# A change to a kernel

A Trainium2 kernel in Tile. Each change is traced through the code before it is run; then its result is given, and at the end why.

## The reference

~~~python
import numpy as np
def setup_inputs():
    batch, m, k, n = 16, 512, 512, 512
    return {
        "a": np.random.randn(batch, k, m).astype(np.float32),
        "b": np.random.randn(batch, n, k).astype(np.float32),
    }
def reference(a: np.ndarray, b: np.ndarray) -> np.ndarray:
    return np.matmul(a.transpose(0, 2, 1), b.transpose(0, 2, 1)).astype(np.float32)
import numpy as _np_drawn
_drawn = setup_inputs
def setup_inputs():
    _np_drawn.random.seed(27415084)
    return _drawn()
~~~

## The kernel

This version passes the check below.

~~~python
from contextlib import ExitStack
import concourse.bass as bass
import concourse.tile as tile
from concourse import bass_utils, mybir
from concourse.masks import make_identity
from concourse._compat import with_exitstack
@with_exitstack
def kernel_body(
    ctx: ExitStack,
    tc: tile.TileContext,
    a: bass.AP,
    b: bass.AP,
    out: bass.AP,
):
    nc = tc.nc
    P = 128
    B, K, M = a.shape
    _, N, _ = b.shape
    KO = K // P
    MO = M // P
    NO = N // P
    f32 = mybir.dt.float32
    cdt = mybir.dt.bfloat16
    a_v = a.rearrange("b (ki ko) m -> b ki ko m", ko=KO)
    b_v = b.rearrange("b (ni no) k -> b ni no k", no=NO)
    out_v = out.rearrange("b (mi mo) n -> b mi mo n", mo=MO)
    const = ctx.enter_context(tc.tile_pool(name="const", bufs=1))
    identity = const.tile([P, P], f32)
    make_identity(nc, identity)
    a_pool = ctx.enter_context(tc.tile_pool(name="a_pool", bufs=5))
    b_pool = ctx.enter_context(tc.tile_pool(name="b_pool", bufs=5))
    ac_pool = ctx.enter_context(tc.tile_pool(name="ac_pool", bufs=3))
    bt_pool = ctx.enter_context(tc.tile_pool(name="bt_pool", bufs=3))
    o_pool = ctx.enter_context(tc.tile_pool(name="o_pool", bufs=6))
    psum_t = ctx.enter_context(tc.tile_pool(name="psum_t", bufs=4, space=bass.MemoryType.PSUM))
    psum_o = ctx.enter_context(tc.tile_pool(name="psum_o", bufs=4, space=bass.MemoryType.PSUM))
    LAG = 3
    o_tiles = {}
    for i in range(B):
        b_sb = b_pool.tile([P, NO, K], f32)
        nc.sync.dma_start(b_sb, b_v[i])
        a_sb = a_pool.tile([P, KO, M], f32)
        nc.sync.dma_start(a_sb, a_v[i])
        a_bf = ac_pool.tile([P, KO, M], cdt)
        for rk in range(KO):
            nc.scalar.copy(a_bf[:, rk, :], a_sb[:, rk, :])
        a_br = a_bf.rearrange("p rk (pm rm) -> p rk rm pm", rm=MO)
        b_sr = b_sb.rearrange("p no (pk rk) -> p no rk pk", rk=KO)
        bt_sb = bt_pool.tile([P, KO, N], cdt)
        bt_w = bt_sb.rearrange("p rk (ni no) -> p rk no ni", no=NO)
        for rk in range(KO):
            bt_ps = psum_t.tile([P, NO, P], f32)
            for no in range(NO):
                nc.tensor.transpose(bt_ps[:, no, :], b_sr[:, no, rk, :], identity)
            nc.vector.tensor_copy(bt_w[:, rk, :, :], bt_ps)
        o_sb = o_pool.tile([P, MO, N], f32)
        o_tiles[i] = o_sb
        for rm in range(MO):
            o_ps = psum_o.tile([P, N], f32)
            for rk in range(KO):
                nc.tensor.matmul(
                    o_ps,
                    a_br[:, rk, rm, :],
                    bt_sb[:, rk, :],
                    start=(rk == 0),
                    stop=(rk == KO - 1),
                )
            if rm % 2 == 0:
                nc.scalar.copy(o_sb[:, rm, :], o_ps)
            else:
                nc.vector.tensor_copy(o_sb[:, rm, :], o_ps)
        if i >= LAG:
            nc.sync.dma_start(out_v[i - LAG], o_tiles.pop(i - LAG))
    for j in range(B - LAG, B):
        nc.sync.dma_start(out_v[j], o_tiles.pop(j))
_INS = ['a', 'b']
_OUTS = [((16, 512, 512), 'float32')]
def kernel(**inputs):
    import numpy as _np
    import concourse.bacc as _bacc
    import concourse.tile as _tile
    from concourse import mybir as _mybir
    from concourse.bass_utils import run_bass_kernel_spmd as _run
    nc = _bacc.Bacc("TRN2", target_bir_lowering=False, num_devices=1)
    arrays, args = {}, []
    for name in _INS:
        a = _np.ascontiguousarray(inputs[name])
        if a.dtype.kind in "iu":
            a = a.astype(_np.int64)
        arrays[f"in_{name}_dram"] = a
        args.append(nc.dram_tensor(f"in_{name}_dram", a.shape, _mybir.dt.from_np(a.dtype), kind="ExternalInput").ap())
    for i, (shape, dtype) in enumerate(_OUTS):
        dt = _mybir.dt.from_np(_np.dtype(dtype))
        args.append(nc.dram_tensor(f"out_{i}_dram", shape, dt, kind="ExternalOutput").ap())
    with _tile.TileContext(nc) as tc:
        kernel_body(tc, *args)
    r = _run(nc, [arrays], core_ids=[0])
    got = tuple(r.results[0][f"out_{i}_dram"] for i in range(len(_OUTS)))
    return got[0]
~~~

## The check

Each version is built for the chip and then run in the instruction-level simulator with its race detector on. The run must end, and the outputs must be finite and agree with the reference within bounds. A version can fail by a data race, a semaphore race, a deadlock, NaN or inf, wrong values, a read of memory that it has not written, or a refusal by the build. The simulator fills memory that was never written with NaN and refuses most reads of bytes that still belong to an earlier tile. Tile gives a tile its slot at its first write; tiles of one tag take their slots in the order in which the code first writes them, while other ready work may be reordered; a deadlock over slots is found when the kernel is built. The race detector takes semaphore waits and drains, with what follows from them, as order. Queue order serves between TensorE's matmuls and transposes, except in the row-tile case below; on another engine it does not order a compute instruction's write after an earlier compute instruction's read, whatever the distance. It also counts as data races, when nothing orders them, two engines on one PSUM bank and 32-partition quadrant, reads included; two matmuls from different row tiles of one tiling mode into one bank and quadrant; and two Pool instructions in which different Q7 cores both read or both write the same 16 partitions, the cores being counted from each operand's start partition. A wait on an engine's compute instruction covers its earlier compute instructions. Most reads of SBUF or PSUM bytes last written under another tensor's name are refused, padding included.

## Change 1, to the kernel above

~~~diff
--- before.py
+++ after.py
@@ -17,62 +17,166 @@
     B, K, M = a.shape
     _, N, _ = b.shape
     KO = K // P
+    KJ = KO // 2
     MO = M // P
     NO = N // P
+    assert B % 2 == 0
     f32 = mybir.dt.float32
     cdt = mybir.dt.bfloat16
     a_v = a.rearrange("b (ki ko) m -> b ki ko m", ko=KO)
     b_v = b.rearrange("b (ni no) k -> b ni no k", no=NO)
     out_v = out.rearrange("b (mi mo) n -> b mi mo n", mo=MO)
-    const = ctx.enter_context(tc.tile_pool(name="const", bufs=1))
-    identity = const.tile([P, P], f32)
-    make_identity(nc, identity)
-    a_pool = ctx.enter_context(tc.tile_pool(name="a_pool", bufs=5))
-    b_pool = ctx.enter_context(tc.tile_pool(name="b_pool", bufs=5))
-    ac_pool = ctx.enter_context(tc.tile_pool(name="ac_pool", bufs=3))
-    bt_pool = ctx.enter_context(tc.tile_pool(name="bt_pool", bufs=3))
-    o_pool = ctx.enter_context(tc.tile_pool(name="o_pool", bufs=6))
-    psum_t = ctx.enter_context(tc.tile_pool(name="psum_t", bufs=4, space=bass.MemoryType.PSUM))
-    psum_o = ctx.enter_context(tc.tile_pool(name="psum_o", bufs=4, space=bass.MemoryType.PSUM))
-    LAG = 3
-    o_tiles = {}
-    for i in range(B):
-        b_sb = b_pool.tile([P, NO, K], f32)
-        nc.sync.dma_start(b_sb, b_v[i])
-        a_sb = a_pool.tile([P, KO, M], f32)
-        nc.sync.dma_start(a_sb, a_v[i])
-        a_bf = ac_pool.tile([P, KO, M], cdt)
-        for rk in range(KO):
-            nc.scalar.copy(a_bf[:, rk, :], a_sb[:, rk, :])
-        a_br = a_bf.rearrange("p rk (pm rm) -> p rk rm pm", rm=MO)
-        b_sr = b_sb.rearrange("p no (pk rk) -> p no rk pk", rk=KO)
-        bt_sb = bt_pool.tile([P, KO, N], cdt)
-        bt_w = bt_sb.rearrange("p rk (ni no) -> p rk no ni", no=NO)
-        for rk in range(KO):
-            bt_ps = psum_t.tile([P, NO, P], f32)
-            for no in range(NO):
-                nc.tensor.transpose(bt_ps[:, no, :], b_sr[:, no, rk, :], identity)
-            nc.vector.tensor_copy(bt_w[:, rk, :, :], bt_ps)
-        o_sb = o_pool.tile([P, MO, N], f32)
-        o_tiles[i] = o_sb
-        for rm in range(MO):
-            o_ps = psum_o.tile([P, N], f32)
-            for rk in range(KO):
-                nc.tensor.matmul(
-                    o_ps,
-                    a_br[:, rk, rm, :],
-                    bt_sb[:, rk, :],
-                    start=(rk == 0),
-                    stop=(rk == KO - 1),
-                )
-            if rm % 2 == 0:
-                nc.scalar.copy(o_sb[:, rm, :], o_ps)
-            else:
-                nc.vector.tensor_copy(o_sb[:, rm, :], o_ps)
-        if i >= LAG:
-            nc.sync.dma_start(out_v[i - LAG], o_tiles.pop(i - LAG))
-    for j in range(B - LAG, B):
-        nc.sync.dma_start(out_v[j], o_tiles.pop(j))
+    LOADS = 4
+    OUTS = 7
+    LAG = 5
+    with tc.tile_critical():
+        sb = lambda name, shape, dt: ctx.enter_context(nc.sbuf_tensor(name, shape, dt))
+        ps = lambda name, shape, dt: ctx.enter_context(nc.psum_tensor(name, shape, dt))
+        sem = lambda name: ctx.enter_context(nc.semaphore(name))
+        a_sb = [sb(f"a_sb{s}", [P, KO, M], f32) for s in range(LOADS)]
+        b_sb = [sb(f"b_sb{s}", [P, NO, K], f32) for s in range(LOADS)]
+        o_sb = [sb(f"o_sb{s}", [P, MO, N], f32) for s in range(OUTS)]
+        a_bf = [sb(f"a_bf{s}", [P, KO, M], cdt) for s in range(4)]
+        b_bf = [sb(f"b_bf{s}", [P, NO, K], cdt) for s in range(2)]
+        bt_sb = [sb(f"bt_sb{s}", [P, KJ, N], f32) for s in range(2)]
+        identity = sb("identity", [P, P], f32)
+        bt_ps = [ps(f"bt_ps{s}", [P, KJ, NO, P], f32) for s in range(2)]
+        o_ps = [ps(f"o_ps{s}", [P, N], f32) for s in range(MO)]
+        a_in = [sem(f"a_in{s}") for s in range(LOADS)]
+        b_in = [sem(f"b_in{s}") for s in range(LOADS)]
+        o_out = [sem(f"o_out{s}") for s in range(OUTS)]
+        turned = sem("turned")
+        summed = sem("summed")
+        id_go = sem("id_go")
+        bc_go = sem("bc_go")
+        bt_go = sem("bt_go")
+        ac_go = sem("ac_go")
+        oa_go = sem("oa_go")
+        od_go = sem("od_go")
+        def transposes(pe, x, y):
+            w = b_bf[x][:].bitcast(f32).rearrange("p no (pk j) -> p no j pk", j=KJ)
+            for j in range(KJ):
+                for no in range(NO):
+                    last = pe.transpose(bt_ps[y][:, j, no, :], w[:, no, j, :], identity[:])
+            last.then_inc(turned, 1)
+        def take(pe, s):
+            pe.wait_ge(s, 1).then_inc(s, -1)
+        def matmuls(pe, x, y, waits):
+            a_r = a_bf[x][:].rearrange("p rk (pm rm) -> p rk rm pm", rm=MO)
+            bt_h = bt_sb[y][:].bitcast(cdt).rearrange("p j (n h) -> p j h n", h=2)
+            for rm in range(MO):
+                waits(rm)
+                for rk in range(KO):
+                    last = pe.matmul(
+                        o_ps[rm][:],
+                        a_r[:, rk, rm, :],
+                        bt_h[:, rk // 2, rk % 2, :],
+                        start=(rk == 0),
+                        stop=(rk == KO - 1),
+                    )
+                last.then_inc(summed, 1)
+        with nc.Block() as block:
+            @block.sync
+            def _(sp):
+                for i in range(B + LAG):
+                    s, use = i % LOADS, i // LOADS
+                    if i < B:
+                        if use:
+                            sp.wait_ge(turned, i - LOADS + 1)
+                        sp.dma_start(b_sb[s][:], b_v[i]).then_inc(b_in[s], 16)
+                        if use:
+                            sp.wait_ge(summed, MO * (i - LOADS) + 1)
+                        sp.dma_start(a_sb[s][:], a_v[i]).then_inc(a_in[s], 16)
+                    j = i - LAG
+                    if j >= 0:
+                        if j + 1 < B:
+                            sp.wait_ge(summed, MO * (j + 2))
+                        else:
+                            sp.wait_ge(oa_go, 4)
+                            sp.wait_ge(od_go, 4)
+                        sp.dma_start(out_v[j], o_sb[j % OUTS][:]).then_inc(o_out[j % OUTS], 16)
+                for s in range(OUTS):
+                    sp.wait_ge(o_out[s], 16 * len(range(s, B, OUTS)))
+            @block.gpsimd
+            def _(pool):
+                pool.memset(identity[:], 0.0).then_inc(id_go, 1)
+                pool.wait_ge(id_go, 1)
+                pool.affine_select(
+                    out=identity[:],
+                    in_=identity[:],
+                    compare_op=mybir.AluOpType.not_equal,
+                    fill=1.0,
+                    base=0,
+                    pattern=[[-1, P]],
+                    channel_multiplier=1,
+                ).then_inc(id_go, 1)
+            @block.vector
+            def _(dve):
+                def cast(i):
+                    dve.wait_ge(b_in[i % LOADS], 16 * (i // LOADS + 1))
+                    dve.tensor_copy(b_bf[i % 2][:], b_sb[i % LOADS][:]).then_inc(bc_go, 1)
+                def turn(i):
+                    dve.wait_ge(turned, i + 1)
+                    dve.tensor_copy(
+                        bt_sb[i % 2][:].rearrange("p j (ni no) -> p j ni no", no=NO),
+                        bt_ps[i % 2][:].rearrange("p j no ni -> p j ni no"),
+                    ).then_inc(bt_go, 1)
+                cast(0)
+                cast(1)
+                turn(0)
+                for i in range(B):
+                    if i + 1 < B:
+                        turn(i + 1)
+                    if i >= OUTS:
+                        dve.wait_ge(o_out[i % OUTS], 16 * (i // OUTS))
+                    for rm in (1, 3):
+                        dve.wait_ge(summed, MO * i + rm + 1)
+                        dve.tensor_copy(o_sb[i % OUTS][:, rm, :], o_ps[rm][:]).then_inc(od_go, 1)
+                        if rm == 1 and i + 2 < B:
+                            cast(i + 2)
+            @block.scalar
+            def _(act):
+                def cast(i):
+                    act.wait_ge(a_in[i % LOADS], 16 * (i // LOADS + 1))
+                    act.copy(a_bf[i % 4][:], a_sb[i % LOADS][:]).then_inc(ac_go, 1)
+                cast(0)
+                for i in range(B):
+                    if i + 1 < B:
+                        cast(i + 1)
+                    if i >= OUTS:
+                        act.wait_ge(o_out[i % OUTS], 16 * (i // OUTS))
+                    for rm in (0, 2):
+                        act.wait_ge(summed, MO * i + rm + 1)
+                        act.copy(o_sb[i % OUTS][:, rm, :], o_ps[rm][:]).then_inc(oa_go, 1)
+            @block.tensor
+            def _(pe):
+                def steady(rm):
+                    take(pe, (oa_go, od_go)[rm % 2])
+                def first(rm):
+                    pass
+                def last(rm):
+                    pe.wait_ge((oa_go, od_go)[rm % 2], 1 + rm // 2)
+                def multiply(x, y, waits):
+                    take(pe, bt_go)
+                    take(pe, ac_go)
+                    matmuls(pe, x, y, waits)
+                def turn(x):
+                    take(pe, bc_go)
+                    transposes(pe, x, x)
+                pe.wait_ge(id_go, 2)
+                turn(0)
+                turn(1)
+                multiply(0, 0, first)
+                turn(0)
+                multiply(1, 1, steady)
+                with pe.Fori(0, (B - 4) // 2) as _i:
+                    turn(1)
+                    multiply(2, 0, steady)
+                    turn(0)
+                    multiply(3, 1, steady)
+                multiply(2, 0, steady)
+                turn(1)
+                multiply(3, 1, last)
 _INS = ['a', 'b']
 _OUTS = [((16, 512, 512), 'float32')]
 def kernel(**inputs):
~~~

### Trace

1. The diff, hunk by hunk.
 - Constants: `KJ = 2`, `LOADS = 4`, `OUTS = 7`, `LAG = 5`. Tile pools give way to one `tile_critical` with hand-named tensors.
 - SBUF: `a_sb`, `b_sb` ×4, `o_sb` ×7, `a_bf` ×4, `b_bf` ×2, `bt_sb` ×2 (f32, KJ wide), `identity`.
 - PSUM: `bt_ps` ×2, two banks each; `o_ps` ×4, one bank each.
 - Semaphores: `a_in`, `b_in`, `o_out` per slot; `turned`, `summed` counting up; `id_go`, `bc_go`, `bt_go`, `ac_go`, `oa_go`, `od_go`, of which the last five are consumed by `take`.
 - Helpers `transposes`, `take`, `matmuls`.
 - Five engine streams. The PE stream has a `Fori` of (16-4)//2 = 6 trips.

2. Space. SBUF per partition: 32 + 32 + 56 + 16 + 8 + 8 + 0.5 = 152.5 KiB, under about 208 KiB. PSUM: 2·4 KiB + 4·2 KiB = 16 KiB, exactly eight banks. Each transpose writes 512 bytes inside one bank, and each matmul fills one.

3. Does packing two bf16 into one f32 keep the indices? `b_bf` seen as f32 has 256 columns, column 2·pk+j holding k = 4·pk+2j+h. The transpose puts pk on partitions. The Trainium skill's PSUM page says transposes write the input dtype uncast, so the pair's bits pass. `turn` on DVE writes n = ni·4+no, which matches `b_v`. The read `bt_h[:, rk // 2, rk % 2, :]` takes k = 4·pk+rk, the same as `a_v`. The index arithmetic agrees.

4. Identity: Pool memset raises `id_go` to 1, Pool waits on 1, `affine_select` raises it to 2, and PE waits for 2 before its first transpose. Ordered.

5. `b_bf` and `b_sb`. DVE `cast(i + 2)` overwrites `b_bf[i % 2]`, last read by transposes of batch i, and DVE already waited `turned >= i + 1` in `turn(i)`. Load i into `b_sb` waits `turned >= i - 3`, and those transposes took the cast's `bc_go`. For i=4 that is turned 1: batch 0 was cast and turned. Both closed.

6. `bt_ps` and `bt_sb`. PE turns batch 2 into `bt_ps[0]` after multiply of batch 0 took `bt_go`, which follows DVE's read of it. DVE `turn(i + 1)` writes `bt_sb` last read by batch i-1, after DVE waited `summed >= 4(i-1)+4`. For i=1: batch 0 complete at 4. Closed.

7. `o_ps`. Batch 0 takes nothing; batches 1 to 14 each take two from `oa_go` and two from `od_go`; batch 15 only waits for 1, 1, 2, 2. Increments total 32 on each, takes 28, leaving 4, which SP awaits for output 15. Before batch 15's copies the values never pass 2, so the 4 cannot come early. For j < 15, `summed >= 4(j+2)` follows batch j+1's waits on batch j's copies. Ordered.

8. `o_sb`. Batch 7 waits `o_out[0] >= 16`, batch 14 waits 32. Output 0 is issued in SP trip 5 after summed 8, which batch 7 does not gate. No cycle appears. SP's load of batch 6 waits turned 3 and summed 9, both reachable with earlier loads. PE's turn of batch i+2 needs DVE's cast after batch i's rm=1, which needs summed of that batch. No cycle there either.

9. `a_bf`: which slot does each side use? ACT writes `a_bf[i % 4]`: batches 0,1,2,3,4,5,6 use 0,1,2,3,0,1,2. PE by hand: `multiply(0, 0, first)` is batch 0, `multiply(1, 1, steady)` batch 1. The first loop trip has `multiply(2, 0, steady)` for batch 2 and `multiply(3, 1, steady)` for batch 3. Second trip: the same two lines serve batches 4 and 5, so they read `a_bf[2]` and `a_bf[3]`, while ACT put these batches in slots 0 and 1. The y index of period two is right; the x index for a ring of four is not, as the trip covers only two batches. Batch 4 is multiplied by batch 2's a. The same happens for 5, 8, 9, 12 and 13; batches 6, 7, 10, 11, 14 and 15 hit the proper slots.

10. Is the mistaken read also unordered with a write? The next write of `a_bf[2]` is ACT's `cast(6)`, issued at ACT's i=5. Before it ACT has waited for summed 4·4+2+1 = 19 (batch 4, rm=2) and `a_in[2] >= 32`, whose load waited on summed 9. Batch 4's rm=3 matmuls, giving summed 20, read `a_bf[2]` too, and nothing ACT waited for covers them. In the other direction, those matmuls wait on `od_go` from DVE's batch 3 copy, not on `cast(6)`. So four reads of `a_bf[2]` stand unordered against the write. Queue order on PE does not reach ACT.

11. Does it repeat? `cast(7)` writes `a_bf[3]` after summed 23, against batch 5's rm=3 reads ending at 24: the same gap. Under the intended slots, `cast(6)` would meet only batch 2's reads, done by summed 12, so the waits were sized for a ring of four.

12. Other `a_bf`/`a_sb` points: load i of a waits summed 4(i-4)+1, after batch i-4 took its `ac_go`; closed. The takes on `bc_go`, `bt_go` and `ac_go` count one producer and one consumer each, so the n-th take needs the n-th increment.

13. Weighing. The slot error gives finite wrong products for six batches, seen only at comparison after the run. The same error leaves `cast(6)` unordered with batch 4's last matmul group on every schedule, and the race detector meets that during the run, first. A data race on `a_bf[2]` is the forecast, with wrong values behind it.

Verdict before the run: it fails with a data race (chance of passing: 3 in 100).

### Result

The version failed with a data race.

~~~text
RaceCondition: Single-core race (core 0)
WRITE(a_bf2) without proper synchronization with prior op READ(a_bf2) which is PE instruction #125, but this WRITE is only synchronized with PE instructions through #124.
Prior Instruction I-511 :  PE Matmult out=[dt.float32@o_ps3_set:[[512, 128], [1, 512]]] in=[dt.bfloat16@bt_sb0_set:[[2048, 128], [2, 512]], dt.bfloat16@a_bf2_set+3:[[2048, 128], [4, 128]]] start_tensor_calc=True stop_tensor_calc=False tile_size=(128, 128) tile_position=(0, 0) 
Current Instruction I-337 : ACT TensorCopy wait:S[a_in2]>=32 out=[dt.bfloat16@a_bf2_set:[[2048, 128], [1, 2048]]] in=[dt.float32@a_sb2_set:[[2048, 128], [1, 2048]]]  update:S[ac_go]++1
~~~

## Trying a fix

Steps 9 and 10 found this fault. PE #125, counting transposes and matmuls, opens batch 4's `rm=3` group, hence `a_bf2_set+3`; #124 ends `rm=2`, all that ACT's `cast(6)` has waited for. The two-batch `Fori` body must become a four-batch one, matching `a_bf[i % 4]`.

~~~diff
--- before.py
+++ after.py
@@ -21,5 +21,5 @@
     MO = M // P
     NO = N // P
-    assert B % 2 == 0
+    assert B % 4 == 0
     f32 = mybir.dt.float32
     cdt = mybir.dt.bfloat16
@@ -170,9 +170,13 @@
                 turn(0)
                 multiply(1, 1, steady)
-                with pe.Fori(0, (B - 4) // 2) as _i:
+                with pe.Fori(0, (B - 4) // 4) as _i:
                     turn(1)
                     multiply(2, 0, steady)
                     turn(0)
                     multiply(3, 1, steady)
+                    turn(1)
+                    multiply(0, 0, steady)
+                    turn(0)
+                    multiply(1, 1, steady)
                 multiply(2, 0, steady)
                 turn(1)
~~~

Three trips of four batches cover 2 to 13, so every batch reads its own `a_bf` slot, and batches 14 and 15 stay on slots 2 and 3. `cast(6)` then meets only batch 2's reads, finished at summed 12, against the 19 ACT waited for. The order of turns and takes, their counts and the memory stay as they were. The remaining risk is a fault the race hid, such as the packed transposes' values or the final waits on 4; both recount correctly. Chance of passing: 90 in 100.

The patched version passed the check.

The run confirms that the patched version has no race the detector reports and that its outputs agree with the reference; it was not run on a chip. The patch cures the fault without an added wait: the ring of four and the order of turns and takes stay. It gives up batch counts that are even but not multiples of four, and lengthens the loop body to four batches.

## Why change 1 failed

A wait orders only what it covers, and PE's queue order does not reach ACT. The check's race rule decides this, and the Trainium skill's overview agrees that engines synchronise only through semaphores. Before the change, Tile tracked each `a_bf` tile and made those waits itself. A chip would be harmed: by the code, batch 4 uses batch 2's `a` even when the overwrite comes late (not run).

The trace in hindsight. The forecast before the first run was right. Steps 9 and 10 decided it: the first by unrolling two loop trips against a ring of four, the second by turning that into an unordered pair. Step 11's twin, 23 against 24, recounts too, though the message names one pair. The result settles that the race is met first; the wrong values of batches 4, 5, 8, 9, 12 and 13 follow from the code but were not reported. The patched version has neither fault. Its pass supports the index arithmetic of step 3 and the token counts of step 7 in the simulator only.

To carry over. Where one engine's stream is unrolled and another runs a hardware loop with fixed slot numbers, check that the batches per trip are a multiple of the depth of every ring that the loop body indexes by those numbers. When a ring is shortened, recheck that the waits before the write, with what follows from them, cover the final reads of the slot it reuses.
